# A change to a kernel

A Trainium2 kernel in raw Bass. Each change is traced through the code before it is run; then its result is given, and at the end why.

## The inputs

From the reference program:

~~~python
D_MODEL = 1024
BATCH = 1
SEQ = 512
DEPTH = 2
DEC_BATCH = 1
DEC_SEQ = 64
PAST_LEN = 128
CHUNK = 64
Q_BLOCK = 128
DSA_Q_BLOCK = 32
NORM_EPS = 1e-6
SUBLN_EPS = 1e-5
N_EVEN = (DEPTH + 1) // 2
N_ODD = DEPTH // 2
MLA_HEADS = 8
MLA_NOPE = 128
MLA_ROPE = 64
MLA_V = 128
Q_LORA = 384
KV_LORA = 256
ROPE_THETA = 10000.0
MLA_SCALE = (MLA_NOPE + MLA_ROPE) ** -0.5
DIFF_HEADS = 8
DIFF_DIM = 64
DIFF_SCALE = DIFF_DIM ** -0.5
DIFF_QK = DIFF_HEADS * 2 * DIFF_DIM
DSA_HEADS = 8
DSA_DIM = 128
DSA_W = DSA_HEADS * DSA_DIM
DSA_SCALE = DSA_DIM ** -0.5
IDX_HEADS = 8
IDX_DIM = 64
IDX_SCALE = IDX_DIM ** -0.5 * IDX_HEADS ** -0.5
DSA_TOPK = 256
NUM_BUCKETS = 32
MAX_DISTANCE = 128
REL_HEADS = 8
D_FF = -(-8 * D_MODEL // (3 * 256)) * 256
IN_EVEN = Q_LORA + KV_LORA + MLA_ROPE + 3 * DIFF_QK
SPLIT_EVEN = [Q_LORA, Q_LORA + KV_LORA, Q_LORA + KV_LORA + MLA_ROPE,
              Q_LORA + KV_LORA + MLA_ROPE + DIFF_QK, Q_LORA + KV_LORA + MLA_ROPE + 2 * DIFF_QK]
~~~

The reference program's inputs, by name, type and shape:

~~~text
x_prompt: float32 [1, 512, 1024]
x_sample: float32 [1, 64, 1024]
cache_mla_ckv: float32 [1, 1, 128, 256]
cache_mla_kpe: float32 [1, 1, 128, 64]
cache_diff_k: float32 [1, 1, 128, 8, 128]
cache_diff_v: float32 [1, 1, 128, 8, 128]
cache_dsa_k: float32 [1, 1, 128, 8, 128]
cache_dsa_v: float32 [1, 1, 128, 8, 128]
cache_dsa_kidx: float32 [1, 1, 128, 64]
g_attn_even: float32 [1, 1024]
w_in_even: float32 [1, 1024, 3776]
g_q_lora: float32 [1, 384]
w_q_up: float32 [1, 384, 1536]
g_kv_lora: float32 [1, 256]
w_kv_up: float32 [1, 256, 2048]
lambda_q1: float32 [1, 64]
lambda_k1: float32 [1, 64]
lambda_q2: float32 [1, 64]
lambda_k2: float32 [1, 64]
g_diff_subln: float32 [1, 128]
w_out_even: float32 [1, 2048, 1024]
g_attn_odd: float32 [1, 1024]
w_in_odd: float32 [1, 1024, 3656]
w_out_odd: float32 [1, 1024, 1024]
rel_bias_table: float32 [32, 8]
g_ffn: float32 [2, 1024]
w_gate: float32 [2, 1024, 2816]
w_up: float32 [2, 1024, 2816]
w_down: float32 [2, 2816, 1024]
g_final: float32 [1024]
~~~

## The kernel

This version passes the check below. Parts that the changes do not touch are left out, as marked.

~~~python
import math
from contextlib import ExitStack
import numpy as np
import concourse.bass as bass
from concourse import mybir
F32 = mybir.dt.float32
F32R = mybir.dt.float32r
BF16 = mybir.dt.bfloat16
ALU = mybir.AluOpType
ACT = mybir.ActivationFunctionType
P = 128
D = 1024
DT = D // P
# ... lines 14 to 16 left out
HALF = NT // 2
# ... lines 18 to 22 left out
HEADS = 8
# ... lines 24 to 34 left out
TOPK_PROMPT = min(256, SEQ // 4)
TOPK_SAMPLE = min(256, (PAST + DEC) // 4)
D_FF = 2816
FT = D_FF // P
# ... lines 39 to 44 stand in the diff
UNIT = 8 * P
SLOTS_SHARED, SLOTS_ALL = 3, 4
AHEAD = 2
XPARTS = 4
# ... lines 49 to 60 left out
    def at(self, *name):
        return self.index[name]
    def made(self, *name):
        return self.index[name] + 1
# ... lines 65 to 136 left out
LAST_PART = len(PARTS) - 1
PART_STARTS = tuple(sum(PARTS[:p]) for p in range(len(PARTS)))
# ... lines 139 to 142 left out
def half_of(part):
    return PARTS[part] // 2
def ffn_pairs():
    seq = []
    for p, n in enumerate(PARTS):
        seq += [("gate", PART_STARTS[p] + c) for c in range(1 if p else PLAIN, n)]
        if p < LAST_PART:
# ... lines 150 to 153 left out
NPAIRS = len(FFN_PAIRS)
GATE_AT = {pair[1]: j for j, pair in enumerate(FFN_PAIRS) if pair[0] == "gate"}
DOWN_AT = {pair[1:]: j for j, pair in enumerate(FFN_PAIRS) if pair[0] == "down"}
# ... lines 157 to 171 left out
def token_halves(f):
    p, pos = part_of(f)
    if p == LAST_PART:
# ... lines 175 to 179 left out
def build(nc, a, outs, scratch):
    units, acc, tr, sc, jobs = Order(), Order(), Order(), Order(), Order()
# ... lines 182 to 198 left out
    def scores(name, bank, last={}):
# ... lines 200 to 202 left out
        last[bank] = sc.made(*name)
# ... lines 204 to 316 left out
    prods, copies, sums, mixes, seven_hi, seven_lo, hsums, hsplits, xsums = (Order() for _ in range(9))
# ... lines 318 to 401 left out
    LAST_ROWS = range(4, DT)
    def in_stretches(layer, part, m):
        return layer == 1 and part == len(PARTS) - 1 and m in LAST_ROWS
# ... lines 405 to 411 left out
        part, n = LAST_PART, PARTS[LAST_PART]
# ... lines 413 to 529 left out
    splits, nxt = {}, AHEAD
    for place, last_begun, used in begins:
        splits[place] = []
# ... lines 533 to 547 left out
    with ctx:
        base = (nc.sbuf_base + 63) // 64 * 64
        cursor = [base]
        def at(name, shape, dt, offset):
            return nc.alloc_sbuf_tensor_at(name, shape, dt, offset=offset)
# ... lines 553 to 565 left out
        X = sb("X", [P, DT, NT])
# ... lines 567 to 578 left out
        RSTD = sb("RSTD", [P, NT])
# ... lines 580 to 654 left out
        (G, U, TC, HX), e = overlay(
            shared, ("G", [P, 2, NT], F32), ("U", [P, 2, NT], F32), ("TC", [P, 3, HALF], F32), ("HX", [P, HALF], F32))
# ... lines 657 to 675 left out
        def sem(name):
            return ctx.enter_context(nc.semaphore(name))
        raw_in = [sem(f"raw_in{i}") for i in range(SLOTS_ALL)]
        w_hi, w_lo, w_lo_pool = sem("w_hi"), sem("w_lo"), sem("w_lo_pool")
        acc_done, acc_free = sem("acc_done"), sem("acc_free")
        t_done, t_free = sem("t_done"), sem("t_free")
        s_done, s_free = sem("s_done"), sem("s_free")
        job_hi, job_lo = sem("job_hi"), sem("job_lo")
        pe_hi, pe_lo = sem("pe_hi"), sem("pe_lo")
        x_in = [sem(f"x_in{i}") for i in range(XPARTS)]
        id_in, g_in, c_in, b_in, lam_in, rope_in, cc_in = (
            sem(n) for n in ("id_in", "g_in", "c_in", "b_in", "lam_in", "rope_in", "cc_in"))
        x_turned, x_taken, kp_done, kp_taken = (sem(n) for n in ("x_turned", "x_taken", "kp_done", "kp_taken"))
        qg_hi, v_st, v_ld = sem("qg_hi"), sem("v_st"), sem("v_ld")
        corners = sem("corners")
        bias_in, kc_in, kc_pool, vc_in = [sem(f"bias_in{i}") for i in range(2)], sem("kc_in"), sem("kc_pool"), sem("vc_in")
        kf_out, vf_out, lat_out, kif_out, y_out = (sem(n) for n in ("kf_out", "vf_out", "lat_out", "kif_out", "y_out"))
        keys_made = sem("keys_made")
        chain = sem("dve_chain")
        y_made = sem("y_made")
        Y_MADE = {"q": 1, "k": 2, "v": 3}
        tail_out, tail_hi, tail_lo = sem("tail_out"), sem("tail_hi"), sem("tail_lo")
        setup_c, setup_d = sem("setup_c"), sem("setup_d")
        xg_hi, xg_lo, sq_done, sacc = sem("xg_hi"), sem("xg_lo"), sem("sq_done"), sem("sacc")
        sum_done, sum_read, inv_done, rt_done, rows_done, rstd_done = (
            sem(n) for n in ("sum_done", "sum_read", "inv_done", "rt_done", "rows_done", "rstd_done"))
        lat_sq, sq_added, qg_lo = sem("lat_sq"), sem("sq_added"), sem("qg_lo")
        exp_done, sum_inverse, p_scaled, p_mixed = sem("exp_done"), sem("sum_inverse"), sem("p_scaled"), sem("p_mixed")
        pt_hi = sem("pt_hi")
        b_sq, rb_sqrt = sem("b_sq"), sem("rb_sqrt")
# ... lines 706 to 712 stand in the diff
        h_sum, ht_hi, ht_lo, x_scaled, x_pool = (sem(n) for n in ("h_sum", "ht_hi", "ht_lo", "x_scaled", "x_pool"))
        y_done, y_root, y_rstd = sem("y_done"), sem("y_root"), sem("y_rstd")
        x_first, sq_first, sacc_first, y_first = sem("x_first"), sem("sq_first"), sem("sacc_first"), sem("y_first")
        y_taken = [sem(f"y_taken{c}") for c in range(2)]
        lam_dot, lam_exp, lat_ready, lat_inverse, lat_root, rb_recip = (
            sem(n) for n in ("lam_dot", "lam_exp", "lat_ready", "lat_inverse", "lat_root", "rb_recip"))
        def pair(n):
            return PAIRS[acc_pair[acc.names[n]]]
# ... lines 721 to 726 left out
        def halves(t):
            return t[:, :].rearrange("p (b c) -> p b c", b=2)[:, :, 0:HALF]
        def khalves(t):
            return t[:, :].rearrange("p (b c) -> p b c", b=2)[:, :, 0:KHALF]
        def two(t, n=HALF):
            return t.rearrange("p (b c) -> p b c", b=2)
# ... lines 733 to 758 left out
            start = {1: 0, 2: 2 * P, 3: 5 * P, 4: 9 * P}[t]
            return SCO[0:rows_of(t), start:start + keys_of(t)]
        def sel_cols(t):
# ... lines 762 to 768 stand in the diff
        def lo_count(u):
            return sum(not by_pool(n) for n in units.names[:u + 1])
        def slot_at(u):
            return slot_of[units.names[u]]
# ... lines 773 to 778 stand in the diff
            w_even, w_odd = a["w_in_even"][0], a["w_in_odd"][0]
            def tiles(w, r0, k, c0, n):
                return w[r0:r0 + k * P, c0:c0 + n].rearrange("(k p) m -> p k m", p=P)
            def unit_loads(name):
# ... lines 783 to 802 left out
                if w == "kv":
                    return [(0, 2 * P, tiles(a["w_kv_up"][0], 0, KLT, hh * 2 * HD, 2 * HD))]
                if w == "wo":
                    src = a["w_out_even"][0] if g < 16 else a["w_out_odd"][0]
                    return [(0, 4 * P, tiles(src, (g % 16) * P, 2, name[2] * 4 * P, 4 * P))]
            def raw_view(name, off, n):
                v = RAW[slot_of[name]][:, 0:unit_cols[name]]
                per = {"kv": KLT, "wo": 2}.get(name[0], unit_cols[name] // P)
# ... lines 811 to 813 left out
            def load_unit(*name):
# ... lines 815 to 817 left out
                if slot_of[name] == SLOTS_SHARED:
                    if before_in_slot[name] == ("kv", HEADS - 1):
# ... lines 820 to 859 left out
            def prologue(g):
                for w in ("kv", "pe", "q"):
# ... lines 862 to 874 left out
            def load_next(*place):
                for name in splits[place]:
# ... lines 877 to 890 left out
            def load_pair(layer, j):
# ... lines 892 to 895 left out
                else:
                    _, part, c = FFN_PAIRS[j]
                    n = PARTS[part]
                    sources = [tiles(a["w_down"][layer], PART_STARTS[part] * P, n, m * P, P) for m in (2 * c, 2 * c + 1)]
                for w, src in zip("GU", sources):
                    slot = slot_of[w, layer, j]
                    if j >= 2:
                        if w == "G":
                            sp.wait_ge(mix_made, mixes.made("S4", layer, j - 2))
                        else:
                            sp.wait_ge(s7_lo, seven_lo.made("A22", layer, j - 2))
# ... lines 907 to 909 left out
            def ffn(layer):
# ... lines 911 to 916 left out
                for m in range(DT):
                    slot = slot_of["d", layer, part, m]
                    if m >= SLOTS_ALL:
                        sp.wait_ge(*lo_made(("d", layer, part, m - SLOTS_ALL)))
                    elif m % 2 == 0:
                        sp.wait_ge(mix_made, mixes.made("S4", layer, NPAIRS - 2 + m // 2))
                    else:
                        sp.wait_ge(s7_lo, seven_lo.made("A22", layer, NPAIRS - 2 + m // 2))
# ... lines 925 to 1008 left out
        def job_room(name):
# ... lines 1010 to 1021 left out
            if w == "o":
                before = g - g % 2 - 2
                return (acc_done, acc.made("wo", before, DT - 1)) if before >= 0 else None
# ... lines 1025 to 1045 left out
        def raw_blocks(layer, j):
            w = block_width(j)
            rg, ru = RAW[slot_of["G", layer, j]], RAW[slot_of["U", layer, j]]
            return rg[:, 0:w], rg[:, w:2 * w], ru[:, 0:w], ru[:, w:2 * w]
        def raw_both(layer, j):
            w = block_width(j)
            raw = RAW[slot_of["G", layer, j]]
# ... lines 1053 to 1062 left out
        def tile_made(layer, f):
            return FT * layer + f + 1
        def buffer_of(f):
            return f % 2 if f < PLAIN else GATE_AT[f] % 2
        def g_free(layer, j):
            before = ("gate", j) if j < PLAIN else FFN_PAIRS[j - 2]
            if before[0] == "gate":
                return h_out, tile_made(layer, before[1])
            return x_pool, xsums.made(layer, before[1], 2 * before[2])
        def u_free(layer, j, second):
            before = ("gate", j) if j < PLAIN else FFN_PAIRS[j - 2]
            if before[0] == "down":
                return x_pool, xsums.made(layer, before[1], 2 * before[2] + 1)
            f = before[1]
            p, pos = part_of(f)
            if deferred(f):
                return h_out, tile_made(layer, f)
            if token_halves(f) == "second" and not second:
                return ht_lo, hsplits.made("T4", layer, p, pos - half_of(p))
            return h_lo, tile_made(layer, f)
# ... lines 1083 to 1088 left out
        def result_sums(n):
            first = {3: 512, 4: 0, 5: 512}[n]
            return pair(acc.at("sum", n))[:, first:first + TOK_TILES]
# ... lines 1092 to 1099 stand in the diff
                if acc_prev[name]:
                    pe.wait_ge(acc_free, acc_prev[name])
                return pair(acc.at(*name))
            def unit_ready(*name):
                pe.wait_ge(*lo_made(name))
                return WH[slot_of[name]], WL[slot_of[name]]
            def k_tile(out, wh, wl, col, m, xh, xl, first, last, width=HALF):
                lh, ll = wh[:, col:col + m], wl[:, col:col + m]
                for part, (left, right) in enumerate(((lh, xh), (lh, xl), (ll, xh))):
                    for b in range(2):
                        ins = pe.matmul(out[0:m, 512 * b:512 * b + width], left, right[:, b * width:(b + 1) * width],
                                        start=(first and part == 0), stop=(last and part == 2))
# ... lines 1112 to 1122 left out
            def norm_sum(i):
# ... lines 1124 to 1126 left out
                if i % 2:
                    pe.wait_ge(acc_free, acc.made("wo", 22 if i == 3 else 14, 6))
# ... lines 1129 to 1135 left out
            def project_x(name, wname, k0, k1, norm, m=P, stride=P):
                out = open_pair(*name) if k0 == 0 else pair(acc.at(*name))
# ... lines 1138 to 1157 left out
            def squares_sum(name, lat, added):
                out = open_pair(name)
                pe.wait_ge(sq_added, added)
                token_sums(out, SQL[:, lat, :]).then_inc(acc_done, 1)
            def latent_rows(name, n):
                out = open_pair(name)
# ... lines 1164 to 1173 left out
            out = open_pair("gain")
# ... lines 1175 to 1177 left out
            def latent_tile(i, m):
                wh, wl = unit_ready("lat", i)
                ins = k_tile(pair(acc.at("lat", i)), wh, wl, m * P, P, XGh[:, m, :], XGl[:, m, :], m == 0, m == DT - 1)
# ... lines 1181 to 1183 left out
            open_pair("lat", first)
            for m in range(DT):
# ... lines 1186 to 1189 left out
                if m == 1:
                    pe.wait_ge(c_in, 16 * 7)
                    out = open_pair("gv")
                    pe.transpose(out[0:P, 0:NG], GR[0:NG, :], IDN[0:NG, 0:NG]).then_inc(acc_done, 1)
                if m == 2:
                    pe.wait_ge(setup_c, 7)
                    pe.wait_ge(b_in, 16 * 2)
                    out = open_pair("vrow")
                    pe.matmul(out[0:HEADS, 0:SEQ], TAB[:, :], OH[:, 0:SEQ], start=True, stop=True)
                    pe.matmul(out[0:HEADS, SEQ:REL], TAB[:, :], OH[:, SEQ:REL], start=True, stop=True).then_inc(acc_done, 1)
                if m == 3:
                    open_pair("lat", second)
# ... lines 1202 to 1441 left out
            def seven_product(what, layer, j):
# ... lines 1443 to 1452 left out
                else:
                    _, part, _ = FFN_PAIRS[j]
                    count = half_of(part)
                    if opens_down(j):
                        if what in ("P1", "P5"):
                            pe.wait_ge(h_lo, tile_made(layer, PART_STARTS[part] + count - 1))
                        elif what in ("P2", "P3"):
                            pe.wait_ge(h_lo, tile_made(layer, PART_STARTS[part] + 2 * count - 1))
                        else:
                            pe.wait_ge(ht_lo, hsplits.made("T4" if what == "P4" else "T23", layer, part, count - 1))
                for k in range(count):
# ... lines 1464 to 1471 left out
                    elif isinstance(right, int):
# ... lines 1473 to 1481 left out
            def sum_done_product(layer, j):
                pe.wait_ge(copy_done, copies.made("t3", layer, j))
                pe.wait_ge(s7_lo, seven_lo.made("A22", layer, j))
                seven_product("P4", layer, j)
            def last_product(layer, j):
                pe.wait_ge(sum_made, sums.made("c22", layer, j))
                pe.wait_ge(s7_lo, seven_lo.made("S4", layer, j))
# ... lines 1489 to 1495 left out
            def fifth_product(layer, j):
                pe.wait_ge(s7_lo, seven_lo.made("S12", layer, j))
# ... lines 1498 to 1502 left out
            def sixth_product(layer, j):
                pe.wait_ge(s7_lo, seven_lo.made("S12", layer, j))
                pe.wait_ge(copy_done, copies.made("t1", layer, j))
                seven_product("P6", layer, j)
            def cycle(layer, j):
                pe.wait_ge(s7_lo, seven_lo.made("WG", layer, j))
                if j >= 2:
                    pe.wait_ge(copy_done, copies.made("u1", layer, j - 2))
# ... lines 1511 to 1522 left out
                pe.wait_ge(s7_lo, seven_lo.made("S3", layer, j))
                pe.wait_ge(copy_done, copies.made("t2", layer, j))
                seven_product("P7", layer, j)
            def down_tiles(layer, part, m, k0, k1):
                wh, wl = unit_ready("d", layer, part, m)
                out = pair(acc.at("d", layer, part, m))
                for k in range(k0, k1):
                    pe.wait_ge(h_lo, tile_made(layer, PART_STARTS[part] + k))
                    ins = k_tile(out, wh, wl, k * P, P, HH[:, k, 0, :], HH[:, k, 1, :], k == 0, k == PARTS[part] - 1)
                if k1 == PARTS[part]:
                    ins.then_inc(acc_done, 1)
            def stretch(m, rows):
                wh, wl = unit_ready("d", 1, len(PARTS) - 1, m)
                n = PARTS[-1]
# ... lines 1537 to 1543 left out
            def down_in_stretches():
                here = (1, len(PARTS) - 1)
                for m in LAST_ROWS:
                    pe.wait_ge(acc_free, acc.made("d", *here, 2 if m < 6 else 3))
                    stretch(m, EARLY)
                    turn_result(0, m - 2)
                    turn_result(1, m - 2)
                for m in LAST_ROWS:
                    pe.wait_ge(acc_free, acc.made(*(("sum", 3) if m == DT - 1 else ("early", m))))
                    stretch(m, LATE)
                    if m == LAST_ROWS[0]:
                        for i in (DT - 2, DT - 1):
                            turn_result(0, i)
                            turn_result(1, i)
                        pe.wait_ge(acc_free, acc.made("early", DT - 1))
                        pe.wait_ge(sacc_first, len(LAST_ROWS))
# ... lines 1560 to 1565 left out
            def turn_result(t, m):
                r, c = rows_of(t), m // 4
                if m == 0 and t < 2:
                    pe.wait_ge(acc_free, acc.made("d", 1, len(PARTS) - 1, 1 - t))
                if m % 4 == 0 and t in (2, 3):
                    pe.wait_ge(y_taken[c], t - 1)
                if m % 4 == 0 and t == QT:
                    pe.wait_ge(acc_free, acc.made("d", 1, len(PARTS) - 1, LAST_ROWS[c]))
                if t < 2 and m in LAST_ROWS:
                    pe.wait_ge(y_first, m - LAST_ROWS[0] + 1)
                else:
                    pe.wait_ge(y_done, m + 1)
                ins = pe.transpose(result_bank(t, c)[0:r, (m % 4) * P:(m % 4 + 1) * P], YX[:, m, t * P:t * P + r], IDN[:, :])
                if m % 4 == 3:
                    ins.then_inc(t_done, 1)
            def down(layer, part):
                n = PARTS[part]
                last = (layer, NPAIRS - 1)
                open_pair("d", layer, part, 0)
                pe.wait_ge(sum_made, sums.made("c11", *last))
                pe.wait_ge(s7_lo, seven_lo.made("S4", *last))
                down_tiles(layer, part, 0, 0, 2)
                sum_done_product(*last)
                last_product(*last)
                down_tiles(layer, part, 0, 2, n - 1)
                open_pair("d", layer, part, 1)
# ... lines 1592 to 1611 stand in the diff
                norm = 2 * layer + 1
                pe.wait_ge(t_free, tr.made("p", 15 if layer == 0 else 23, QT))
                def plain(w, m, k0, k1):
                    project_x((w, layer, m), (w, layer, m), k0, k1, norm)
# ... lines 1616 to 1626 left out
                down(layer, LAST_PART)
# ... lines 1628 to 1739 left out
            for t in (2, 3):
                for m in range(4):
                    turn_result(t, m)
            pe.wait_ge(sacc, XFIN * 5 - 1)
            pe.wait_ge(acc_free, acc.made("d", 1, len(PARTS) - 1, DT - 2))
# ... lines 1745 to 1755 left out
        def _(act):
# ... lines 1757 to 1764 left out
            def begin(*place):
                for name in splits[place]:
                    unit_hi(name)
# ... lines 1768 to 1788 left out
            def x_tile(m, norm, gcol, x_made):
                act.wait_ge(*x_made)
                if norm < 4:
                    act.activation(XGh[:, m, :], X[:, m, :], ACT.Copy, scale=GV[:, gcol + m:gcol + m + 1]).then_inc(xg_hi, 1)
# ... lines 1793 to 1795 left out
                act.activation(squares_of(norm, m), X[:, m, :], ACT.Square).then_inc(sq_done, 1)
# ... lines 1797 to 1984 left out
            def tail(h, norm):
# ... lines 1986 to 1991 left out
                for m in range(DT):
                    if m == 4:
                        begin("wo", h - 1, 1)
                    x_tile(m, norm, GOFF[norm], (acc_free, acc.made("wo", h - 1, m)))
            def seven_copy(what, layer, j):
                act.wait_ge(prod_done, prods.made({"t1": "P1", "t2": "P6", "t3": "P7", "u1": "P4"}[what], layer, j))
                if what == "u1":
# ... lines 1999 to 2004 left out
                act.activation(dst, sum_bank(j), ACT.Copy).then_inc(copy_done, 1)
            def seven_high(what, layer, j):
                w = block_width(j)
                if what in ("WG", "A22"):
                    raw = "G" if what == "WG" else "U"
# ... lines 2010 to 2020 left out
                act.activation(blocks_of(layer, what, w)[0], src, ACT.Copy).then_inc(s7_hi, 1)
            def gate(layer, f, ready):
                act.wait_ge(*ready)
                g = G[:, buffer_of(f), :]
                act.activation(g, g, ACT.Silu).then_inc(sg_done, 1)
            def hidden_hi(layer, f):
                p, pos = part_of(f)
                here = HH[:, hidden_at(f), 0, :]
                act.wait_ge(h_out, tile_made(layer, f))
# ... lines 2030 to 2032 left out
                elif pos >= 2:
# ... lines 2034 to 2061 left out
            def ahead(layer, part, m, reader):
                act.wait_ge(prod_done, prods.made(reader, layer, NPAIRS - 1))
                begin("ahead" if m < AHEAD else "d", layer, part, m if m < AHEAD else m - AHEAD)
            def cycle(layer, j):
                this, before, part = j < NPAIRS, j > 0, LAST_PART
# ... lines 2067 to 2086 left out
                if before:
                    seven_copy("u1", layer, j - 1)
# ... lines 2089 to 2110 left out
            def take_plain_up(layer, m):
                act.wait_ge(acc_done, acc.made("u", layer, m))
                act.wait_ge(acc_free, acc.made("g", layer, m))
                act.activation(two(U[:, m, :]), halves(pair(acc.at("u", layer, m))), ACT.Copy).then_inc(acc_free, 1)
            def early_square(m):
                if m == DT - 2:
                    act.activation(SEED[:, :], ONES[:, 0:1], ACT.Sqrt)
                i = m - LAST_ROWS[0]
                if i:
                    act.wait_ge(sacc_first, i)
                else:
                    act.wait_ge(sacc, XFIN * 4 + m)
                act.wait_ge(x_first, i + 1)
# ... lines 2124 to 2130 stand in the diff
                act.activation(RT[:, 0:2], RT[:, 0:2], ACT.Sqrt).then_inc(y_root, 1)
                act.wait_ge(y_rstd, 1)
                for t in range(2):
# ... lines 2134 to 2139 left out
            def ffn(layer):
                norm = 2 * layer + 2
                begin("g", layer, 0)
                for k in range(DT):
                    act.activation(XF[:, k, :], X[:, k, :], ACT.Copy,
                                   scale=GV[:, GOFF[norm - 1] + k:GOFF[norm - 1] + k + 1]).then_inc(xf_done, 1)
                token_sum_hi(layer, 0, 0)
# ... lines 2147 to 2154 stand in the diff
                take_plain_up(layer, 1)
                token_sum_hi(layer, 2, 0)
                for j in range(NPAIRS + 1):
                    cycle(layer, j)
                hidden_hi(layer, FT - 1)
# ... lines 2160 to 2174 stand in the diff
                    act.wait_ge(sacc, XFIN * norm + m)
                    act.activation(SQ[:, :], X[:, m, :], ACT.Square).then_inc(sq_done, 1)
            begin("kv", 0)
# ... lines 2178 to 2255 left out
            late_square(LAST_ROWS[0])
            early_result()
            for m in LAST_ROWS[1:]:
# ... lines 2259 to 2266 left out
        def _(dve):
# ... lines 2268 to 2281 left out
            def begin(*place):
                for name in splits[place]:
                    unit_lo(name)
            def evacuate(name, write):
                dve.wait_ge(acc_done, acc.made(*name))
                write(pair(acc.at(*name))).then_inc(acc_free, 1)
            def times(dst, factor):
                return lambda out: dve.tensor_tensor(two(dst), halves(out), two(factor[:, :]), ALU.mult)
            def add_to_x(m):
                return lambda out: dve.tensor_tensor(two(X[:, m, :]), halves(out), two(X[:, m, :]), ALU.add)
            def x_lo(m, norm):
                gcol = GOFF[norm] + m
                dve.wait_ge(xg_hi, XFIN * norm + m + 1)
                dve.scalar_tensor_tensor(out=XGl[:, m, :], in0=X[:, m, :], scalar=GV[:, gcol:gcol + 1],
                                         in1=XGh[:, m, :].bitcast(F32), op0=ALU.mult, op1=ALU.subtract).then_inc(xg_lo, 1)
# ... lines 2297 to 2306 left out
            def rstd_take(i):
                dve.wait_ge(rows_done, i + 1)
                dve.tensor_copy(RSTD[:, 0:SEQ], S[1])
                dve.tensor_copy(RSTD[:, SEQ:NT], S[0][:, DEC:2 * DEC]).then_inc(rstd_done, 1)
                dve.wait_ge(rstd_done, i + 1)
            def take_x(m):
                dve.wait_ge(x_turned, m + 1)
                dve.tensor_copy(X[:, m, :], (TT, SS)[m % 2][:, 0:NT]).then_inc(x_taken, 1)
# ... lines 2315 to 2325 left out
            dve.tensor_copy(GV[:, 0:DT], pair(acc.at("gain"))[:, 0:DT]).then_inc(acc_free, 1)
# ... lines 2327 to 2330 left out
            for m in range(2, DT):
                take_x(m)
                if m == 3:
                    dve.wait_ge(acc_done, acc.made("gv"))
                    dve.tensor_copy(GV[:, DT:NG], pair(acc.at("gv"))[:, DT:NG]).then_inc(acc_free, 1)
# ... lines 2336 to 2363 left out
            dve.tensor_tensor(BO[lower, 0, :], YQ[lower, :], RSTD[lower, :], ALU.mult).then_inc(kp_taken, 1)
            dve.tensor_tensor(BO[upper, 0, :], YQ[lower, :], RSTD[lower, :], ALU.mult).then_inc(lat_ready, 1)
# ... lines 2366 to 2529 left out
            def b_norm(h):
                dve.wait_ge(acc_done, acc.made("bb", h))
                dve.scalar_tensor_tensor(out=BO[:, h % 2, :], in0=BO[:, h % 2, :], scalar=GSUB[:, 0:1],
                                         in1=pair(acc.at("bb", h))[:, 0:NT], op0=ALU.mult, op1=ALU.mult).then_inc(acc_free, 1)
# ... lines 2534 to 2582 left out
                        evacuate(("wo", *out_tile(h, s)), add_to_x(out_tile(h, s)[1]))
# ... lines 2584 to 2588 left out
                        evacuate(("wo", *out_tile(h, s)), add_to_x(out_tile(h, s)[1]))
# ... lines 2590 to 2626 left out
                        evacuate(("wo", *out_tile(h, s)), add_to_x(out_tile(h, s)[1]))
# ... lines 2628 to 2647 left out
            def tail(h, norm):
# ... lines 2649 to 2654 left out
                for m in range(DT):
# ... lines 2656 to 2660 left out
                    if m:
                        x_lo(m - 1, norm)
                x_lo(DT - 1, norm)
            def mix(what, layer, j):
                w = block_width(j)
                a11, a12, a21, a22 = raw_blocks(layer, j)
                if what == "S1":
                    dve.wait_ge(raw_in[slot_of["U", layer, j]], raw_value["U", layer, j])
                    if j:
                        dve.wait_ge(s7_lo, seven_lo.made("S12", layer, j - 1))
# ... lines 2671 to 2674 left out
                if what == "S2":
                    dve.wait_ge(raw_in[slot_of["G", layer, j]], raw_value["G", layer, j])
                    dve.wait_ge(mix_made, mixes.made("S1", layer, j))
                    ins = dve.tensor_tensor(T[1][:, 0:w], T[0][:, 0:w], a11, ALU.subtract)
                if what == "S3":
                    if j:
                        dve.wait_ge(s7_lo, seven_lo.made("S4", layer, j - 1))
# ... lines 2682 to 2684 left out
                if what == "S4":
                    dve.wait_ge(s7_lo, seven_lo.made("S3", layer, j))
# ... lines 2687 to 2689 left out
            def seven_low(what, layer, j):
                w = block_width(j)
                hi, lo = blocks_of(layer, what, w)
                dve.wait_ge(s7_hi, seven_hi.made(what, layer, j))
                if what == "WG":
                    src = raw_both(layer, j)
                elif what == "A22":
# ... lines 2697 to 2699 left out
                dve.tensor_tensor(lo, src, hi.bitcast(F32), ALU.subtract).then_inc(s7_lo, 1)
            def add_up(what, layer, j):
                q = j % 2
                if what == "c11":
                    dve.wait_ge(copy_done, copies.made("t1", layer, j))
                    dve.wait_ge(prod_done, prods.made("P2", layer, j))
                    dve.wait_ge(*g_free(layer, j))
                    ins = dve.tensor_tensor(G[:, q, FIRST], S[0][:, 0:HALF], TC[:, 0, :], ALU.add)
                if what == "c12":
                    dve.wait_ge(prod_done, prods.made("P3", layer, j))
                    dve.wait_ge(copy_done, copies.made("t2", layer, j))
                    dve.wait_ge(*g_free(layer, j))
                    ins = dve.tensor_tensor(G[:, q, SECOND], late_bank(j), TC[:, 1, :], ALU.add)
                if what == "c22":
                    dve.wait_ge(copy_done, copies.made("t3", layer, j))
                    dve.wait_ge(*u_free(layer, j, True))
                    ins = dve.tensor_tensor(U[:, q, SECOND], late_bank(j), TC[:, 2, :], ALU.add)
                if what == "gr":
                    dve.wait_ge(sum_made, sums.made("c12", layer, j))
                    ins = dve.tensor_tensor(G[:, q, :], G[:, q, :], RSTD[:, :], ALU.mult)
# ... lines 2720 to 2741 left out
            def cycle(layer, j):
                this, before, part = j < NPAIRS, j > 0, LAST_PART
# ... lines 2744 to 2769 left out
                if this:
                    if j + 1 == NPAIRS:
                        begin("ahead", layer, part, 0)
                    elif before:
# ... lines 2774 to 2780 left out
            def early_rows(m):
                made = m - LAST_ROWS[0] + 1
                tmp = U[:, m % 2, EARLY]
                dve.wait_ge(acc_done, acc.made("early", m))
                if made > 2:
                    dve.wait_ge(x_first, made - 2)
                dve.tensor_tensor(tmp, stretch_bank(m)[:, 0:EARLY_ROWS], RSTD[:, EARLY], ALU.mult).then_inc(acc_free, 1)
                dve.wait_ge(acc_free, acc.made("early", m))
                dve.tensor_tensor(X[:, m, EARLY], tmp, X[:, m, EARLY], ALU.add).then_inc(x_first, 1)
                dve.wait_ge(x_first, made)
# ... lines 2791 to 2806 stand in the diff
                link(dve.tensor_tensor(SQB[:, 0:2, :], SQB[:, 0:2, :], SQB[:, 2:4, :], ALU.add))
                dve.tensor_tensor(SACC[:, :], SQB[:, 0, :], SQB[:, 1, :], ALU.add).then_inc(sacc, XFIN)
            def ffn(layer):
# ... lines 2810 to 2819 left out
                evacuate(("g", layer, 0), times(G[:, 0, :], RSTD))
# ... lines 2821 to 2824 left out
                evacuate(("g", layer, 1), times(G[:, 1, :], RSTD))
# ... lines 2826 to 2831 left out
                seven_low("S3", layer, 0)
                for j in range(NPAIRS + 1):
                    cycle(layer, j)
# ... lines 2835 to 2867 stand in the diff
                latent_mean("qsum", Q_LORA)
                write_projection(g, "v")
                query_rstd()
# ... lines 2871 to 2887 left out
            def query_dots(i):
                if i >= 2:
                    dve.wait_ge(job_lo, jobs.made("qi", i - 2))
                evacuate(("qi", i), times(BO[:, i % 2, :], RSTD))
# ... lines 2892 to 2896 left out
            dve.tensor_tensor(YK[0:n, 0:NT].rearrange("p (b c) -> p b c", b=2), halves(pair(acc.at("ki")))[0:n],
                              two(RSTD[0:n, :]), ALU.mult).then_inc(acc_free, 1)
# ... lines 2899 to 2971 left out
            late_rows(LAST_ROWS[0])
# ... lines 2973 to 2978 left out
            for m in LAST_ROWS[1:]:
# ... lines 2980 to 2990 left out
        def _(pool):
            def begin(*place):
                for name in splits[place]:
                    if by_pool(name):
                        slot, n = slot_of[name], unit_cols[name]
                        pool.wait_ge(w_hi, units.made(*name))
                        pool.tensor_tensor(WL[slot][:, 0:n], RAW[slot][:, 0:n], WH[slot][:, 0:n].bitcast(F32),
                                           ALU.subtract).then_inc(w_lo_pool, 1)
            def job(*name):
                src, hi, lo = job_of(name)
                pool.wait_ge(job_hi, jobs.made(*name))
                pool.tensor_tensor(lo, src, hi.bitcast(F32), ALU.subtract).then_inc(job_lo, 1)
# ... lines 3003 to 3008 stand in the diff
                            if i:
                                pool.wait_ge(sacc_first, i)
                            pool.wait_ge(sq_first, i + 1)
                            pool.tensor_tensor(SACC[:, EARLY], SACC[:, EARLY], SQ[:, EARLY], ALU.add).then_inc(sacc_first, 1)
                    pool.wait_ge(sq_done, n + 1)
                    if norm == 4 and m in LAST_ROWS:
                        pool.wait_ge(sacc, n)
                        pool.tensor_tensor(SACC[:, LATE], SACC[:, LATE], SQ[:, LATE], ALU.add).then_inc(sacc, 1)
                        continue
# ... lines 3018 to 3117 left out
            def tail(h, norm):
# ... lines 3119 to 3125 left out
                begin("wo", h - 1, 0)
                begin("wo", h - 1, 1)
            def hidden_product(layer, f):
                p, pos = part_of(f)
                q, made, kind = buffer_of(f), tile_made(layer, f), token_halves(f)
                g, u = G[:, q, :], U[:, q, :]
# ... lines 3132 to 3136 left out
                else:
                    pool.wait_ge(copy_done, copies.made("u1", layer, GATE_AT[f]))
# ... lines 3139 to 3141 left out
                else:
                    first = u[:, FIRST]
                    if deferred(f):
                        first = HX[:, :]
                        if p > 1:
                            pool.wait_ge(h_lo, tile_made(layer, PART_STARTS[p - 1]))
# ... lines 3148 to 3161 left out
            def hidden_lo(layer, f):
# ... lines 3163 to 3165 left out
                pool.wait_ge(h_hi, tile_made(layer, f))
                if kind != "first" and not deferred(f):
                    pool.tensor_tensor(lo, u, hi.bitcast(F32), ALU.subtract).then_inc(h_lo, 1)
                else:
                    second = kept_t1(pos) if kind == "first" else kept_b12(pos)
                    pool.tensor_tensor(lo[:, FIRST], HX[:, :] if deferred(f) else u[:, FIRST], hi[:, FIRST].bitcast(F32), ALU.subtract)
                    pool.tensor_tensor(lo[:, SECOND], second, hi[:, SECOND].bitcast(F32), ALU.subtract).then_inc(h_lo, 1)
            def sums_lo(layer, f):
# ... lines 3174 to 3180 left out
                pool.wait_ge(h_lo, tile_made(layer, f))
# ... lines 3182 to 3186 left out
            def add_down(layer, j):
                _, part, c = FFN_PAIRS[j]
                for m, t, ready in ((2 * c, G, ((sum_made, sums.made("c11", layer, j)), (sum_made, sums.made("c12", layer, j)))),
# ... lines 3190 to 3193 left out
                    pool.tensor_tensor(t[:, j % 2, :], t[:, j % 2, :], RSTD[:, :], ALU.mult).then_inc(x_scaled, 1)
                    pool.wait_ge(x_scaled, n)
                    if part:
                        pool.wait_ge(x_pool, xsums.made(layer, part - 1, m))
                    pool.tensor_tensor(X[:, m, :], t[:, j % 2, :], X[:, m, :], ALU.add).then_inc(x_pool, 1)
# ... lines 3199 to 3242 left out
            pool.wait_ge(acc_done, acc.made("d", 0, len(PARTS) - 1, 0))
# ... lines 3244 to 3269 left out
            def scale_projection(what):
                y = {"q": YQ[:, :], "k": raw_keys(17)[:, 0:NT], "v": raw_values(17)[:, 0:NT]}[what]
                pool.wait_ge(acc_free, acc.made(what, 17))
                pool.tensor_tensor(y, y, RSTD[:, :], ALU.mult).then_inc(y_made, 1)
# ... lines 3274 to 3330 left out
~~~

## The check

Each version is built for the chip and then run in the instruction-level simulator with its race detector on. The run must end, and the outputs must be finite and agree with the reference within bounds. A version can fail by a data race, a semaphore race, a deadlock, NaN or inf, wrong values, a read of memory that it has not written, or a refusal by the build. The simulator fills memory that was never written with NaN and refuses most reads of bytes that still belong to an earlier tile. The race detector takes semaphore waits and drains, with what follows from them, as order. Queue order serves between TensorE's matmuls and transposes, except in the row-tile case below; on another engine it does not order a compute instruction's write after an earlier compute instruction's read, whatever the distance. It also counts as data races, when nothing orders them, two engines on one PSUM bank and 32-partition quadrant, reads included; two matmuls from different row tiles of one tiling mode into one bank and quadrant; and two Pool instructions in which different Q7 cores both read or both write the same 16 partitions, the cores being counted from each operand's start partition. A wait on an engine's compute instruction covers its earlier compute instructions. Most reads of SBUF or PSUM bytes last written under another tensor's name are refused, padding included.

## Change 1, to the kernel above

~~~diff
--- before.py
+++ after.py
@@ -39,6 +39,7 @@
 EARLY_ROWS = 2 * P
 PARTS = (6, 6, 6, 4)
 PLAIN = 2
+OPENED = 3
 BLOCK = 4 * P
 EVEN_LAT = Q_LORA + KV_LORA + ROPE
 ODD_IDX = 3 * HEADS * HD
@@ -706,7 +707,7 @@
         sco_done, late_weighed, late_sco, sel_done = (sem(n) for n in ("sco_done", "late_weighed", "late_sco", "sel_done"))
         kidx_hi, kidx_lo = sem("kidx_hi"), sem("kidx_lo")
         prod_done, copy_done, sum_made, mix_made = (sem(n) for n in ("prod_done", "copy_done", "sum_made", "mix_made"))
-        s7_hi, s7_lo, x_added = sem("s7_hi"), sem("s7_lo"), sem("x_added")
+        s7_hi, s7_lo, x_added, d_scaled = sem("s7_hi"), sem("s7_lo"), sem("x_added"), sem("d_scaled")
         xf_done, xd_made, tb_hi, tb_lo = (
             sem(n) for n in ("xf_done", "xd_made", "tb_hi", "tb_lo"))
         sg_done, h_out, h_hi, h_lo = (sem(n) for n in ("sg_done", "h_out", "h_hi", "h_lo"))
@@ -762,7 +763,8 @@
             start = {1: 0, 2: 2 * P, 3: 5 * P, 4: 9 * P}[t]
             return start, keys_of(t)
         def by_pool(name):
-            return name[0] in ("q", "k", "v", "kv", "pe") or (name[0] == "wo" and name[1] >= HEADS)
+            return (name[0] in ("q", "k", "v", "kv", "pe") or (name[0] == "wo" and name[1] >= HEADS)
+                    or (name[0] == "d" and name[3] >= SLOTS_ALL))
         def lo_made(name):
             upto = units.names[:units.made(*name)]
             return (w_lo_pool if by_pool(name) else w_lo), sum(by_pool(n) == by_pool(name) for n in upto)
@@ -773,6 +775,7 @@
         GOFF = {0: 0, 1: DT, 2: 2 * DT, 3: 3 * DT, 4: 4 * DT}
         GQ, GKV, GS = 5 * DT, 5 * DT + QLT, 5 * DT + QLT + KLT
         XFIN = DT
+        SCALED = DT
         block = ctx.enter_context(nc.Block())
         @block.sync
         def _(sp):
@@ -1092,8 +1095,6 @@
         def stretch_bank(m):
             return pair(acc.at("d", 1, len(PARTS) - 1, m))[:, 512 * (m % 2):512 * (m % 2 + 1)]
         EARLY, LATE = slice(0, EARLY_ROWS), slice(EARLY_ROWS, NT)
-        def down_made(layer, part, m):
-            return DT * layer + m + 1
         @block.tensor
         def _(pe):
             def open_pair(*name):
@@ -1592,20 +1593,22 @@
                 pe.wait_ge(s7_lo, seven_lo.made("S12", *last))
                 pe.wait_ge(mix_made, mixes.made("S4", *last))
                 down_tiles(layer, part, 1, 0, n - 1)
-                down_tiles(layer, part, 0, n - 1, n)
-                down_tiles(layer, part, 1, n - 1, n)
-                for m in range(2, DT):
+                open_pair("d", layer, part, 2)
+                pe.wait_ge(copy_done, copies.made("u1", *last))
+                down_tiles(layer, part, 2, 0, n - 1)
+                for m in range(OPENED):
+                    down_tiles(layer, part, m, n - 1, n)
+                for m in range(OPENED, DT):
                     if in_stretches(layer, part, m):
                         continue
                     open_pair("d", layer, part, m)
-                    if m == 2:
-                        pe.wait_ge(copy_done, copies.made("u1", *last))
                     if m == 3:
                         pe.wait_ge(sum_made, sums.made("c12", *last))
                     down_tiles(layer, part, m, 0, n)
-                    if layer == 1 and part == len(PARTS) - 1:
-                        turn_result(0, m - 2)
-                        turn_result(1, m - 2)
+                if layer == 1 and part == len(PARTS) - 1:
+                    for m in range(2):
+                        turn_result(0, m)
+                        turn_result(1, m)
                 if layer == 1 and part == len(PARTS) - 1:
                     down_in_stretches()
             def ffn(layer):
@@ -2124,7 +2127,7 @@
                 act.activation(SQ[:, EARLY], X[:, m, EARLY], ACT.Square).then_inc(sq_first, 1)
             def late_square(m):
                 act.wait_ge(sacc, XFIN * 4 + m)
-                act.wait_ge(x_added, down_made(1, len(PARTS) - 1, m))
+                act.wait_ge(x_added, m - LAST_ROWS[0] + 1)
                 act.activation(SQ[:, LATE], X[:, m, LATE], ACT.Square).then_inc(sq_done, 1)
             def early_result():
                 act.wait_ge(acc_free, acc.made("sum", 3))
@@ -2147,8 +2150,8 @@
                 root(2 * layer + 1)
                 token_sum_hi(layer, 1, 1)
                 begin("u", layer, 0)
+                take_plain_up(layer, 0)
                 gate(layer, 0, (acc_free, acc.made("g", layer, 0)))
-                take_plain_up(layer, 0)
                 seven_high("WG", layer, 0)
                 gate(layer, 1, (acc_free, acc.made("g", layer, 1)))
                 seven_high("S12", layer, 0)
@@ -2160,15 +2163,12 @@
                 part = LAST_PART
                 ahead(layer, part, 3, "P4")
                 for m in range(DT):
-                    if m >= 2 and ("d", layer, part, m) in splits and not in_stretches(layer, part, m):
-                        begin("d", layer, part, m)
-                    if in_stretches(layer, part, m) and m == LAST_ROWS[0]:
-                        begin("d", layer, part, m)
-                        begin("d", layer, part, m + 1)
+                    if m < AHEAD + 2:
+                        begin("d", layer, part, AHEAD + m)
                     if in_stretches(layer, part, m):
                         early_square(m)
                         continue
-                    act.wait_ge(x_added, down_made(layer, part, m))
+                    act.wait_ge(acc_free, acc.made("d", layer, part, m))
                     if norm < 4:
                         act.activation(XGh[:, m, :], X[:, m, :], ACT.Copy,
                                        scale=GV[:, GOFF[norm] + m:GOFF[norm] + m + 1]).then_inc(xg_hi, 1)
@@ -2791,16 +2791,23 @@
                 dve.tensor_scalar(YX[:, m, EARLY], X[:, m, EARLY], GV[:, GOFF[4] + m:GOFF[4] + m + 1], None,
                                   ALU.mult).then_inc(y_first, 1)
             def late_rows(m):
-                made = down_made(1, len(PARTS) - 1, m)
+                made = m - LAST_ROWS[0] + 1
                 tmp = U[:, m % 2, LATE]
                 dve.wait_ge(acc_done, acc.made("d", 1, len(PARTS) - 1, m))
-                dve.wait_ge(x_added, made - 2)
+                if made > 2:
+                    dve.wait_ge(x_added, made - 2)
                 dve.tensor_tensor(tmp, stretch_bank(m)[:, 0:NT - EARLY_ROWS], RSTD[:, LATE], ALU.mult).then_inc(acc_free, 1)
                 dve.wait_ge(acc_free, acc.made("d", 1, len(PARTS) - 1, m))
                 dve.tensor_tensor(X[:, m, LATE], tmp, X[:, m, LATE], ALU.add).then_inc(x_added, 1)
                 dve.wait_ge(x_added, made)
                 dve.tensor_scalar(YX[:, m, LATE], X[:, m, LATE], GV[:, GOFF[4] + m:GOFF[4] + m + 1], None,
                                   ALU.mult).then_inc(y_done, 1)
+            def add_scaled(layer, part, m):
+                out = halves(pair(acc.at("d", layer, part, m)))
+                dve.wait_ge(acc_done, acc.made("d", layer, part, m))
+                dve.tensor_tensor(out, out, two(RSTD[:, :]), ALU.mult).then_inc(d_scaled, 1)
+                dve.wait_ge(d_scaled, SCALED * layer + m + 1)
+                dve.tensor_tensor(two(X[:, m, :]), out, two(X[:, m, :]), ALU.add).then_inc(acc_free, 1)
             def add_squares(norm):
                 dve.wait_ge(sq_done, XFIN * norm + DT)
                 link(dve.tensor_tensor(SQB[:, 0:4, :], SQB[:, 0:4, :], SQB[:, 4:8, :], ALU.add))
@@ -2835,33 +2842,26 @@
                 part = LAST_PART
                 begin("d", layer, part, 0)
                 begin("d", layer, part, 1)
+                dve.wait_ge(h_lo, tile_made(layer, FT - 1))
+                dve.wait_ge(x_pool, xsums.made(layer, LAST_PART - 1, DT - 1))
+                for m in range(OPENED):
+                    add_scaled(layer, part, m)
                 for m in range(DT):
-                    if m >= 2 and ("d", layer, part, m) in splits and not in_stretches(layer, part, m):
-                        begin("d", layer, part, m)
-                    if in_stretches(layer, part, m) and m == LAST_ROWS[0]:
-                        begin("d", layer, part, m)
-                        begin("d", layer, part, m + 1)
-                    tmp = G[:, m % 2, :]
-                    if m == 0:
-                        dve.wait_ge(h_lo, tile_made(layer, FT - 1))
-                        dve.wait_ge(x_pool, xsums.made(layer, LAST_PART - 1, DT - 1))
-                        dve.wait_ge(acc_free, acc.made("u", layer, 1))
-                    if m >= 2 and not in_stretches(layer, part, m):
-                        dve.wait_ge(x_added, down_made(layer, part, m - 2))
-                    if in_stretches(layer, part, m):
-                        early_rows(m)
-                        continue
-                    evacuate(("d", layer, part, m), times(tmp, RSTD))
-                    dve.wait_ge(acc_free, acc.made("d", layer, part, m))
-                    dve.tensor_tensor(X[:, m, :], tmp, X[:, m, :], ALU.add).then_inc(x_added, 1)
-                    if norm < 4 and m:
-                        x_lo(m - 1, norm)
-                    if norm == 4:
-                        dve.wait_ge(x_added, down_made(layer, part, m))
+                    if m >= OPENED:
+                        if in_stretches(layer, part, m):
+                            early_rows(m)
+                        else:
+                            add_scaled(layer, part, m)
+                    if norm < 4:
+                        if m >= OPENED:
+                            x_lo(m - OPENED, norm)
+                    elif m < LAST_ROWS[0]:
+                        dve.wait_ge(acc_free, acc.made("d", layer, part, m))
                         dve.tensor_scalar(YX[:, m, :], X[:, m, :], GV[:, GOFF[4] + m:GOFF[4] + m + 1], None,
                                           ALU.mult).then_inc(y_done, 1)
                 if norm < 4:
-                    x_lo(DT - 1, norm)
+                    for m in range(DT - OPENED, DT):
+                        x_lo(m, norm)
             def prologue(g):
                 begin("kv", g)
                 write_projection(g, "k")
@@ -3003,6 +3003,8 @@
             def add_squares(norm):
                 for m in range(DT if norm < 4 else DT - 1):
                     n = XFIN * norm + m
+                    if norm in (2, 4) and m < AHEAD + 2:
+                        begin("d", norm // 2 - 1, LAST_PART, AHEAD + m)
                     if norm == 4 and m == LAST_ROWS[0]:
                         pool.wait_ge(sacc, n)
                         for i in range(len(LAST_ROWS)):
~~~

### Trace

1. Hunks in order.
- `OPENED = 3`.
- New semaphore `d_scaled`.
- `by_pool` now includes "d" units with m >= 4, which moves their `w_lo` counts to `w_lo_pool`.
- `SCALED = DT`; `down_made` is removed.
- PE `down`: tile 2 is opened and run for k 0..2 before the last k of tiles 0, 1 and 2. The wait on copy u1 moves with it. The four `turn_result` calls come after tile 3.
- ACT `late_square` waits for `x_added` 1..4.
- ACT `ffn`: `take_plain_up(layer, 0)` goes before gate 0.
- ACT row loop: begins places 2..5 at m = 0..3 and waits for `acc_free` in place of `x_added`.
- DVE `late_rows`: counts restart at 1.
- DVE `add_scaled`: scales in PSUM, then adds to X.
- DVE row loop: reordered, and the `G` temporary is gone.
- Pool `add_squares`: begins places 2..5 for norms 2 and 4.

2. Are tiles 0, 1 and 2 open in separate banks? `in_stretches` covers rows 4..7 of layer 1. In `down_in_stretches`, rows 4 and 5 wait for d2 free and rows 6 and 7 for d3. `turn_result` uses the banks freed by d0 and d1. This describes four pairs for d0..d3. Each group has its own banks, so the `first_mm` of one does not clear the written-bits of another, which the Trainium skill's PSUM page limits to the bank and quadrants written. The allocation lines are left out, but these waits agree on the layout.

3. Is d2's pair idle when it opens early? Formerly d2 came after `h_lo` of tile FT-1. Now it is guarded by its own `acc_prev` wait and `copy_done` u1 of the last pair. P1, P6, P7 and P4 go through `sum_bank(j)`, copied by t1, t2, t3 and u1. In `cycle`, PE waits for u1 of j-2, which fits two alternating sum banks. The last u1 copy covers earlier ACT copies. The late bank has its own wait, `sums.made("c12", *last)`, still before d3. Assignment of the banks is left out; the explicit waits give d2 the sum pair and d3 the late pair. No missing wait is visible.

4. Can that early wait lock? P4 is issued in `sum_done_product` and the final product in `last_product`, both before tile 1. ACT's u1 copy needs P4 and a free `U`, which rests on pair j-2. Weights for d2 are at place ("d", 3, 0), begun by ACT in the ahead sequence and by DVE after its cycles. Those need only products already issued. k = 0..2 needs tile FT-2, not FT-1. The last k needs FT-1 from Pool, which on the printed lines waits for no d tile of the same layer before it. It closes.

5. Counts of the accumulation order: PE finishes d0, d1, d2 in that order and then d3, so `acc_done` keeps its order. DVE frees d0, d1, d2, d3 in the same order. Layer 0 goes on to d7.

6. The removed `dve.wait_ge(acc_free, acc.made("u", layer, 1))` ordered ACT's increment for u1 before DVE's for d0. Is it now a semaphore race? DVE still waits for `h_lo` of tile FT-1. Pool's `hidden_lo` waits for `h_hi`, which ACT makes in `hidden_hi(FT-1)`, after `take_plain_up(layer, 1)` on ACT. A wait on an engine's compute instruction covers its earlier compute instructions, so the ACT increment precedes. Closed.

7. `add_scaled`, layer 0, m = 0: waits for d0, multiplies PSUM by `RSTD`, increments `d_scaled` to 1, waits for 0+0+1, adds PSUM to X, and increments `acc_free`. At m = 7 the value is 8. Layer 1, m = 0: value 9; m = 3: 12, with rows 4..7 not using it. Only DVE increments it. Each instruction has one PSUM input and one SBUF input; outputs are fp32. The skill's PSUM page permits VectorE fp32 writes and one PSUM tensor input. Shapes are [128, 2, 288] on all operands. The next matmul in the pair waits for `acc_free`, which now comes after both reads.

8. Who reads X? ACT waits for `acc_free` of d m, which is raised by the X add itself. `x_lo` waits for `xg_hi`, so it follows both the add and ACT. The YX write waits for `acc_free` of its m. DVE's X adds follow `x_pool` for the last down of the part before. Closed.

9. `x_lo` order for norm 2: m = 3 gives 0, m = 4 gives 1, m = 7 gives 4, then 5, 6, 7. Each tile occurs once, in order, so `xg_lo` counts stand.

10. `x_added` in layer 1: `late_rows(4)` raises it to 1, row 7 to 4. `late_square(4)` waits for 1. For rows 6 and 7, the temporary waits for 1 and 2. For rows 4 and 5, the earlier `U` readers include Pool's hidden products and adds, covered by `h_lo` and `x_pool`. Early and late columns are disjoint. Every old printed use of `down_made` is replaced.

11. Weights d4..d7. ACT begins place 2 at m = 0 up to place 5 at m = 3; with AHEAD = 2 these are d4..d7. The old loop began these same places in both layers; its membership test fits places 6 and 7 being absent in layer 0. The construction of `splits` is left out. Pool begins the same four places at its m = 0..3. Norm 2 gives layer 0 and norm 4 gives layer 1. DVE begins only places 0 and 1, units d2 and d3. `lo_made` counts the Pool units by the same predicate, so SP and PE wait on the right semaphore.

12. Does Pool lock against ACT? ACT at m = 3 must write WH for d7, whose slot had d3, so d3 must be complete. PE's d3 needs `c12`, `h_lo` up to tile FT-1 and weights whose low parts DVE makes. ACT then squares row 3. Pool at m = 0 waits for `w_hi` of d4, then for square 0; at m = 3 for `w_hi` of d7. PE d4 waits for that Pool product and for d2 free. DVE `x_lo(0)` comes after `add_scaled(3)`, and ACT's tile 0 needs only d0 free. No cycle. WL of the slot is rewritten only after `w_hi`, whose `unit_hi` has to respect PE's reads; that body is left out, and Pool already relies on it for other units.

13. Layer 1 transposes: after d3, PE waits for d1 free, d0 free and `y_done` 1 and 2. DVE produces these after d0..d2, before waiting for d3. Next, row 4 early waits for d2 free; `turn_result(0, 2)` needs `y_done` 3. Rows 0..3 are produced in order by DVE before `early_rows(4)`. No cycle.

14. The swap of gate 0: `take_plain_up(0)` waits for u0 done and g0 free, both without need of gate 0. Gate 0's own wait is then already met, and `acc_free` remains g0, u0, g1, u1.

15. Riskiest access: the early writes of d2 into the former sum banks, closed by the `copy_done` u1 wait. Next is the Pool hand-over of d4..d7, closed by `w_hi` and `w_lo_pool`. No fault follows from the printed lines; the forecast is a pass, with residual doubt in the left-out placement and `unit_hi` lines.

Verdict before the run: it passes the check (chance of passing: 80 in 100).

### Result

The version deadlocked.

~~~text
DeadlockException: Deadlock detected!
simulate(): machine quiescent with 19 timeline(s) still parked — deadlock:
  core 0 I-17996: parked on SemWait { wait: SyncWait { sync_type: semaphore, id: 160, ant_name: Some("inv_done"), wait_mode: sem_ge_imm, wait_value: Some(3), wait_reg: None }, receive_overhead_ns: 8 }
  core 0 I-22765: parked on SemWait { wait: SyncWait { sync_type: semaphore, id: 158, ant_name: Some("sum_done"), wait_mode: sem_ge_imm, wait_value: Some(3), wait_reg: None }, receive_overhead_ns: 7 }
  core 0 I-25714: parked on SemWait { wait: SyncWait { sync_type: semaphore, id: 113, ant_name: Some("job_hi"), wait_mode: sem_ge_imm, wait_value: Some(68), wait_reg: None }, receive_overhead_ns: 35 }
[cut]
~~~

## Trying a fix

The three printed lines show waits for `inv_done` 3, `sum_done` 3 and `job_hi` 68; the rest is cut. By emission order they are likely ACT, DVE and Pool. Two norm sums are finished, so the third, norm 2 after layer 0, is missing. Place ("d", layer, part, m) begins unit m + AHEAD: places 2 to 5 begin d4 to d7. In layer 0 the old ACT and DVE loops also began places 6 and 7 if present in `splits`. The change stops at 5 (`m < AHEAD + 2` on ACT, 0 and 1 on DVE). Places 6 and 7 likely hold layer 1's first two weight units. Without them PE cannot reach the norm sum, DVE's inverse and ACT's root starve, and no further job is made. Step 11 took them for absent. Both loops must begin them again, at their old rows, after d7's place; Pool keeps only d4 to d7.

~~~diff
--- before.py
+++ after.py
@@ -2166,4 +2166,6 @@
                     if m < AHEAD + 2:
                         begin("d", layer, part, AHEAD + m)
+                    elif m >= AHEAD + 4 and ("d", layer, part, m) in splits and not in_stretches(layer, part, m):
+                        begin("d", layer, part, m)
                     if in_stretches(layer, part, m):
                         early_square(m)
@@ -2848,4 +2850,6 @@
                     add_scaled(layer, part, m)
                 for m in range(DT):
+                    if m >= AHEAD + 4 and ("d", layer, part, m) in splits and not in_stretches(layer, part, m):
+                        begin("d", layer, part, m)
                     if m >= OPENED:
                         if in_stretches(layer, part, m):
~~~

ACT begins places 6 and 7 at rows 6 and 7, after d7, so `w_hi` keeps unit order. DVE begins them once rows 0 to 5 are freed, which is all ACT's row 6 needs, and even d7 needs only d5 freed. The membership test is the old one, and layer 1 stays excluded. The doubt lies in whether the left-out `splits` hold these units, in who makes their low parts, and in layer 1's tail, which has not yet run. Chance of passing: 77 in 100.

The patched version passed the check.

The pass confirms that the dropped begins were the fault; with no run on a chip, it is confirmed in the simulator only. The patch cures it: the weight splits are issued again at their old rows, and nothing of the change is given up. That places 6 and 7 hold layer 1's first units, and where PE stopped, were guesses at left-out lines. The ACT and DVE hunks were run only together, so neither is proven alone.

## Why change 1 failed

Each split of a weight unit has to be issued once by each engine that makes a part of it; a wait for a count that lacks its increment cannot end. That follows from the kernel's own counts in `lo_made` and its waits in `unit_ready`. Before the change, the two row loops protected this with a test of `splits` for every `m >= 2` in layer 0. A chip would hang too, since the Trainium skill's page on hangs names unsatisfiable semaphore waits as a cause.

The trace in hindsight. Step 11 went wrong: "The old loop began these same places in both layers; its membership test fits places 6 and 7 being absent in layer 0." The printed condition admits m = 2 to 7 in layer 0; only layer 1 stops at 5, through `m == LAST_ROWS[0]` and `m + 1`. Its first clause is true of places 2 to 5; the absence of places 6 and 7 was assumed, not read from any printed line. The patch does nothing for a place that `splits` lacks, so its pass shows that at least one of the two was there. Running the step's own offset past d7 points to the next phase's prefetch, and the removed DVE begins could have been listed beside the added ones.

Step 1 called DVE's loop "reordered" and did not list its removed begins. Step 12 looked for a cycle among waits, which a missing increment does not need. Step 15 rested on step 11. The counts of `d_scaled` in step 7 and `x_added` in step 10 hold, and the patched version keeps those lines.

To carry over. When a change moves or narrows look-ahead work in a loop, list every place that each engine handled before and after, per layer, including the last trips whose look-ahead falls in the next phase. A dropped trip can hang the kernel without any cycle of waits.
